# A change to a kernel

A Trainium2 kernel in Tile. Each change is traced through the code before it is run; then its result is given, and at the end why.

## The inputs

From the reference program:

~~~python
D_MODEL = 2048
BATCH = 1
SEQ = 512
DEPTH = 1
DEC_BATCH = 8
DEC_SEQ = 4
PAST_LEN = 1024
PAGE_SIZE = 128
N_BRANCH = 4
BRANCH_W = D_MODEL // N_BRANCH
CHUNK = 128
A_GROUPS = 4
A_GDIM = BRANCH_W // A_GROUPS
CONV_W = 31
H_C = 4
HD = BRANCH_W // H_C
Q_BLOCK = 128
FORGET_BIAS = 3.0
N_MEM = 256
H_M = 4
HD_M = BRANCH_W // H_M
IN_COLS = 12 * BRANCH_W + H_C + N_BRANCH * D_MODEL
ALPHA = (2 * DEPTH) ** 0.25
BETA = (8 * DEPTH) ** -0.25
LN_EPS = 1e-5
kernel_name = 'hybrid_gated_fox_gmlp_conv_step'
_first_inputs = setup_inputs
_narrow_inputs = setup_inputs
~~~

The reference program's inputs, by name, type and shape:

~~~text
x_prompt: float32 [1, 512, 2048]
x_sample: float32 [8, 4, 2048]
mem_prompt: float32 [1, 256, 2048]
cache_k: float32 [1, 80, 128, 4, 128]
cache_v: float32 [1, 80, 128, 4, 128]
cache_logf: float32 [1, 80, 128, 4]
cache_mem_k: float32 [1, 8, 256, 4, 128]
cache_mem_v: float32 [1, 8, 256, 4, 128]
state_conv: float32 [1, 8, 30, 512]
page_table: int32 [8, 8]
w_in: float32 [1, 2048, 14340]
w_mem_k: float32 [1, 2048, 512]
w_mem_v: float32 [1, 2048, 512]
ln_v_g: float32 [1, 512]
ln_v_b: float32 [1, 512]
w_s: float32 [1, 4, 128, 128]
b_s: float32 [1, 4, 128]
w_dw: float32 [1, 31, 512]
b_dw: float32 [1, 512]
ln_c_g: float32 [1, 512]
ln_c_b: float32 [1, 512]
w_pw: float32 [1, 512, 512]
b_pw: float32 [1, 512]
b_f: float32 [1, 4]
w_branch: float32 [1, 4, 512, 2048]
w_out: float32 [1, 2048, 2048]
ln_g: float32 [1, 2048]
ln_b: float32 [1, 2048]
~~~

## The kernel

This version passes the check below. Parts that the changes do not touch are left out, as marked.

~~~python
from contextlib import ExitStack
import concourse.bass as bass
import concourse.tile as tile
from concourse import mybir
from concourse._compat import with_exitstack
F32 = mybir.dt.float32
F32R = mybir.dt.float32r
I32 = mybir.dt.int32
AF = mybir.ActivationFunctionType
ALU = mybir.AluOpType
AX = mybir.AxisListType
D = 2048
BW = 512
KT = D // 128
HALF = 272
NB = 8
NPG = 8
# ... lines 18 to 21 left out
U_A, V_A, G_A, A_B, B_B, G_B, Q_C, K_C, V_C, F_C = [i * BW for i in range(10)]
G_C = F_C + 4
Q_M = G_C + BW
G_M = Q_M + BW
GATE = G_M + BW
class Side:
# ... lines 28 to 36 stand in the diff
        while self.post:
            self.post.pop(0)()
    def _run(self, c):
# ... lines 40 to 43 left out
    def step(self, n):
        n = list(n)
        for i in range(max(n)):
            for c in range(2):
                if i < n[c] and self.q[c] and self._run(c):
                    n[c] = 0
# ... lines 50 to 55 left out
class Piece:
    def __init__(self, **kw):
        self.steps = (2, 1)
        self.after = None
        self.evac = None
        self.__dict__.update(kw)
@with_exitstack
def hybrid_step(ctx: ExitStack, tc: tile.TileContext, I, O):
    nc = tc.nc
    V, S, G, T, SP = nc.vector, nc.scalar, nc.gpsimd, nc.tensor, nc.sync
# ... lines 66 to 78 stand in the diff
        return big.tile(shape, dt, tag="s2", bufs=4, name=nm(n))
    def st(shape, dt=F32, n="st"):
        return big.tile(shape, dt, tag="st", bufs=8, name=nm(n))
    def ps():
        return ps_p.tile([128, 512], F32, tag="ps", name=nm("ps"))
    def accb():
        return acc_p.tile([128, 512], F32, tag="acc", name=nm("acc"))
    def ct(shape, dt=F32, n="c"):
        return const.tile(shape, dt, name=nm(n))
    w_in = I["w_in"][0]
# ... lines 89 to 92 left out
    memp = I["mem_prompt"][0]
    ck = I["cache_k"][0].rearrange("n p h d -> (n p) (h d)")
    cv = I["cache_v"][0].rearrange("n p h d -> (n p) (h d)")
    clf = I["cache_logf"][0].rearrange("n p h -> n (p h)")
    cmk = I["cache_mem_k"][0]
    cmv = I["cache_mem_v"][0]
    side = Side()
    ident = ct([128, 128], n="ident")
    caus = ct([128, 128], n="caus")
    blku = ct([32, 32], n="blku")
# ... lines 103 to 108 stand in the diff
    idx = big.tile([128, 64], I32, tag="ph", bufs=1, name="idx")
    stats = ct([128, 40], n="stats")
    bf8 = ct([8, 1], n="bf8")
    eps = ct([128, 1], n="eps")
    lf = ct([128, 5, 4], n="lf")
    cq = ct([128, 4, 4], n="cq")
    def tri(out, n, sign, op, fill):
        G.affine_select(out=out, in_=out, pattern=[[sign, n]], base=0, channel_multiplier=-sign,
                        compare_op=op, fill=fill)
    def consts_first():
        G.memset(ident, 0.0)
        G.affine_select(out=ident, in_=ident, pattern=[[-1, 128]], base=0, channel_multiplier=1,
                        compare_op=ALU.not_equal, fill=1.0)
    def consts_rest():
        pf = st([128, 1], n="pf")
        G.iota(pf, pattern=[[0, 1]], base=0, channel_multiplier=1, allow_small_or_imprecise_dtypes=True)
        G.dma_start(out=idx, in_=I["page_table"].rearrange("b g -> (b g)").partition_broadcast(128))
        G.memset(eps, EPS)
        V.memset(bf8, 0.0)
        G.dma_start(out=bf8[0:4], in_=I["b_f"].rearrange("o h -> h o"))
# ... lines 129 to 132 left out
        G.affine_select(out=blku, in_=blku, pattern=[[-4, 8], [0, 4]], base=0, channel_multiplier=1,
                        compare_op=ALU.is_ge, fill=0.0)
        V.tensor_copy(out=expd.rearrange("p (h y) -> p h y", h=4), in_=blku.unsqueeze(1).to_broadcast([32, 4, 32]))
        V.tensor_reduce(out=mhead, in_=ident.rearrange("p (h y) -> p h y", h=4), axis=AX.X, op=ALU.add)
        V.memset(ncr.bitcast(F32), 0.0)
        V.tensor_scalar(out=idx, in0=idx, scalar1=128.0, scalar2=pf, op0=ALU.mult, op1=ALU.add)
# ... lines 139 to 142 left out
        for _ in range(6):
# ... lines 144 to 146 left out
        V.tensor_scalar(out=mnew, in0=b[:, 0:32], scalar1=-1.0, scalar2=-NEG, op0=ALU.add, op1=ALU.mult)
        yield
    def t_cconv():
        w = s2([124, 128], n="wdwr")
        G.dma_start(out=w, in_=I["w_dw"][0].rearrange("j (c p) -> (j c) p", p=128))
        c = s2([16, 128], n="cstr")
        for i, k in enumerate(("b_dw", "ln_c_g", "ln_c_b", "b_pw")):
            G.dma_start(out=c[4 * i:4 * i + 4], in_=I[k].rearrange("o (c p) -> (o c) p", p=128))
        for _ in range(4):
            yield
        b = ps()
        T.transpose(b[:, 0:124], w, ident[0:124, 0:124])
        T.transpose(b[:, 128:144], c, ident[0:16, 0:16])
        t = big.tile([128, 140], F32, tag="ph", bufs=1, name="wdwc")
        V.tensor_copy(out=t[:, 0:124], in_=b[:, 0:124])
        V.tensor_copy(out=t[:, 124:140], in_=b[:, 128:144])
        B["wdw"] = t[:, 0:124].rearrange("p (j c) -> p j c", j=31)
        B["cst"] = t[:, 124:140]
        yield
    xhl = [None] * 4
    xraw, xsraw = [None] * 4, [None] * 4
    def x_load(kg):
        a = slot([128, 4, 512], n="xr")
        xraw[kg] = a
# ... lines 171 to 182 stand in the diff
    def split(hi, lo, src):
        S.activation(out=hi, in_=src, func=AF.Copy)
        V.tensor_tensor(out=lo, in0=src, in1=hi.bitcast(F32), op=ALU.subtract)
    def split_later(hi, lo, src, e=V):
        S.activation(out=hi, in_=src, func=AF.Copy)
        side.later(lambda: e.tensor_tensor(out=lo, in0=src, in1=hi.bitcast(F32), op=ALU.subtract))
    def x_make(kg, k):
        a, b = xraw[kg], xsraw[kg]
        if k == 0:
            xhl[kg] = (slot([128, 4, 2, HALF], F32R, n="xh"), slot([128, 4, 2, HALF], F32R, n="xl"))
        h, l = xhl[kg]
        for hf in range(2):
            p = ps()
            for j in range(2):
                T.transpose(p[:, j * 128:(j + 1) * 128], a[:, 2 * hf + j, k * 128:(k + 1) * 128], ident)
            T.transpose(p[:, 256:272], b[:, hf, k * 128:(k + 1) * 128], ident[0:16, 0:16])
# ... lines 199 to 208 stand in the diff
            p.st[c] = [accb() for _ in p.parts]
# ... lines 210 to 225 stand in the diff
            p.later = evac_col(p, 0)
    def evac_col(p, c):
        return [p.fn(c, i, p.st[c][i][:, 0:hi - lo]) for i, (lo, hi) in enumerate(p.parts)]
    def std_evac(p):
        for f in p.later + evac_col(p, 1):
            if f:
# ... lines 232 to 243 stand in the diff
                    if done:
                        done()
                p.evac = ev
            pieces.append(p)
# ... lines 248 to 250 left out
    def add_proj(col, fn, done=None, **kw):
        for m in range(2):
            add_pair(w_in[:, col + m * 256:col + (m + 1) * 256], xmov,
                     lambda c, hf, a, m=m: fn(2 * m + c, hf, a), done if m == 1 else None, **kw)
    def tcols(j):
        return j // 2, (j % 2) * 128
    B = {}
    def blk(n):
        B[n] = slot([128, 4, 2, HALF], n=n)
        return B[n]
    def lazy(n):
        return B[n] if n in B else blk(n)
    tasks = {}
    def ev_qc(c, hf, a):
        S.activation(out=lazy("qc")[:, c, hf, :], in_=a, func=AF.Copy, scale=QS)
    def ev_kc(c, hf, a):
        V.tensor_copy(out=lazy("kc")[:, c, hf, :], in_=a)
    def ev_vc(c, hf, a):
        S.activation(out=lazy("vcT")[:, c, hf, :], in_=a, func=AF.Copy)
    def tok_major(src, j, bank):
        n = 32 if j == 4 else 128
        if j == 4:
            sm = s2([128, 4, 32], n="sm")
            G.tensor_copy(out=sm.rearrange("p c (x y) -> p c x y", x=2), in_=src[:, :, :, 256:272])
        for c in range(4):
            if j == 4:
                i = sm[:, c, :]
            else:
                hf, o = tcols(j)
                i = src[:, c, hf, o:o + 128]
            T.transpose(bank[0:n, c * 128:(c + 1) * 128], i, ident)
# ... lines 282 to 290 left out
    def t_vtok():
        B["vt"] = slot([128, 4, 512], n="vt")
        for j in range(5):
            n = 32 if j == 4 else 128
            b = ps()
            tok_major(B["vcT"], j, b)
            d = vsC if j == 4 else B["vt"][:, j, :]
            V.tensor_copy(out=d, in_=b[0:n])
# ... lines 299 to 308 stand in the diff
        for kt in range(KT):
            for mp in range(2):
                for hf in range(2):
                    T.matmul(out=p.acc[hf][0:8, 0:HALF], lhsT=p.w[:, kt, :],
# ... lines 313 to 322 left out
        V.tensor_copy(out=zs, in_=zf[:, :, 256:272])
# ... lines 324 to 336 left out
        V.tensor_scalar(out=a, in0=z, scalar1=-1.0, scalar2=None, op0=ALU.mult)
        V.tensor_tensor(out=a, in0=a, in1=z, op=ALU.max)
        S.activation(out=e, in_=a, func=AF.Exp, scale=-1.0)
        V.tensor_scalar(out=u, in0=e, scalar1=1.0, scalar2=None, op0=ALU.add)
        S.activation(out=l, in_=u, func=AF.Ln)
        yield
        V.tensor_scalar(out=m, in0=u, scalar1=1.0, scalar2=None, op0=ALU.is_equal)
        V.tensor_scalar(out=a, in0=u, scalar1=-1.0, scalar2=None, op0=ALU.add)
        V.tensor_tensor(out=a, in0=a, in1=m, op=ALU.add)
        V.reciprocal(out=a, in_=a)
        V.tensor_tensor(out=l, in0=l, in1=a, op=ALU.mult)
        V.tensor_tensor(out=l, in0=l, in1=m, op=ALU.add)
        V.tensor_tensor(out=l, in0=l, in1=e, op=ALU.mult)
        V.tensor_scalar(out=z, in0=z, scalar1=0.0, scalar2=None, op0=ALU.min)
        V.tensor_tensor(out=lf, in0=z, in1=l, op=ALU.subtract)
        SP.dma_start(out=O["lfp"].rearrange("(j p) h -> p j h", p=128), in_=lf[:, 0:4, :])
        SP.dma_start(out=O["lfs"], in_=lf[0:32, 4, :])
# ... lines 354 to 359 left out
        lv = lf[:, 0:4, :].rearrange("p j h -> p (j h)")
        T.matmul(out=b[:, 0:16], lhsT=tt[:, 0:128], rhs=lv, start=True, stop=True)
        T.matmul(out=b[:, 16:32], lhsT=tt[:, 128:256], rhs=lv, start=True, stop=True)
        tot = st([128, 4, 4], n="tot")
        V.tensor_copy(out=cq.rearrange("p j h -> p (j h)"), in_=b[:, 0:16])
        V.tensor_copy(out=tot.rearrange("p j h -> p (j h)"), in_=b[:, 16:32])
# ... lines 366 to 374 left out
        V.tensor_scalar(out=nt, in0=b[0:4], scalar1=-1.0, scalar2=None, op0=ALU.mult)
# ... lines 376 to 385 left out
        V.tensor_reduce(out=nmx[:, 0:groups], in_=P, axis=AX.X, op=ALU.max, negate=True)
# ... lines 387 to 393 left out
    def t_attn_c():
        q, k, vt = B["qc"], B["kc"], B["vt"]
        jobs = [(h, qt) for h in range(4) for qt in range(4)]
        Ps, PTs = {}, {}
# ... lines 398 to 416 left out
        def st_t(h, qt):
# ... lines 418 to 422 left out
            PT = s2([128, 512], n="PT")
            S.activation(out=PT[:, 0:n], in_=b[:, 0:n], func=AF.Copy)
            PTs[h, qt] = PT
        def st_v(h, qt):
            hf, o = tcols(qt)
            PT = PTs.pop((h, qt))
# ... lines 429 to 434 left out
        for i in range(n + 2):
# ... lines 436 to 440 left out
            if 0 <= i - 1 < n:
                st_t(*jobs[i - 1])
                yield
# ... lines 444 to 572 stand in the diff
                T.transpose(b[:, pg * 128:(pg + 1) * 128], L[:, o:o + 128], ident)
            for pg in range(pc):
                d = PT[:, kc * pc + pg, :, 0:16].rearrange("p b (h t) -> p b h t", h=4)
                i = b[:, pg * 128:(pg + 1) * 128].rearrange("p (h b t) -> p b h t", h=4, b=8)
                if pg % 2:
                    V.tensor_copy(out=d, in_=i)
                else:
                    S.activation(out=d, in_=i, func=AF.Copy)
# ... lines 581 to 587 stand in the diff
        def final(g, Oa):
            b = ps()
# ... lines 590 to 597 left out
        for i, (g, pg) in enumerate(vo):
            if pg == 0:
                ob = ps()
            vr = vl.pop(i)
# ... lines 602 to 682 stand in the diff
            mem["k"] = [s2([128, 512], n="mk") for _ in range(2)]
            for j in range(2):
                S.activation(out=mem["k"][j], in_=mem["a", 0, j], func=AF.Copy)
                SP.dma_start(out=O["mkp"][j * 128:(j + 1) * 128], in_=mem["k"][j])
# ... lines 687 to 698 left out
    def t_attn_m():
        q, mkv = B["qm"], B["mkv"]
        jobs = [(h, hf) for h in range(4) for hf in range(2)]
        Ps, PTs = {}, {}
# ... lines 703 to 740 left out
    def ev_gate(n, br, wait=()):
        tmp = {}
        def fn(c, hf, a):
            if br not in B:
                side.finish(*[tasks[t] for t in wait])
                B[br] = (slot([128, 4, 2, HALF], F32R, n="bh"), slot([128, 4, 2, HALF], F32R, n="bl"))
            if c % 2 == 0 and hf == 0:
                tmp[0] = kt_t([128, 2, 2, HALF], n="sg")
            sg = tmp[0][:, c % 2, hf, :]
            S.activation(out=sg, in_=a, func=AF.Sigmoid)
            V.tensor_tensor(out=sg, in0=a, in1=sg, op=ALU.mult)
            def rest():
                V.tensor_tensor(out=sg, in0=sg, in1=B[n][:, c, hf, :], op=ALU.mult)
                split(B[br][0][:, c, hf, :], B[br][1][:, c, hf, :], sg)
            return rest
        return fn
    hacc = [None] * 4
    def add_gates(i, br, first, afters=None):
        for m in range(8):
            sgs = {}
            def ev_sig(c, hf, a, sgs=sgs):
                if not sgs:
                    sgs[0] = kt_t([128, 2, 2, HALF], n="gs")
                S.activation(out=sgs[0][:, c, hf, :], in_=a, func=AF.Sigmoid)
            def ev_prod(c, hf, a, sgs=sgs, m=m):
                mt = 2 * m + c
                if hacc[mt // 4] is None:
                    hacc[mt // 4] = slot([128, 4, 2, HALF], n="h")
                hd = hacc[mt // 4][:, mt % 4, hf, :]
                s = sgs[0][:, c, hf, :]
                if first:
                    V.tensor_tensor(out=hd, in0=a, in1=s, op=ALU.mult)
                else:
                    V.tensor_tensor(out=s, in0=a, in1=s, op=ALU.mult)
                    G.tensor_tensor(out=hd, in0=hd, in1=s, op=ALU.add)
            col = GATE + i * D + m * 256
            add_pair(w_in[:, col:col + 256], xmov, ev_sig, after=afters if m == 7 else None)
            add_pair(w_branch[i, :, m * 256:(m + 1) * 256], [lambda: flat(B[br])], ev_prod)
    def ev_va(c, hf, a):
        S.activation(out=lazy("va")[:, c, hf, :], in_=a, func=AF.Gelu_apprx_tanh)
    def ev_ua(c, hf, a):
        S.activation(out=lazy("ua")[:, c, hf, :], in_=a, func=AF.Gelu_apprx_tanh)
    def t_a():
# ... lines 784 to 786 left out
        lng, lnb = cA[:, 1024:1536], cA[:, 1536:2048]
        wsS = cA[0:32, 2048:2176].rearrange("p (g b t) -> p g b t", g=4, b=8)
# ... lines 789 to 800 stand in the diff
        for j in range(5):
            n = 32 if j == 4 else 128
            b = ps()
            tok_major(B["va"], j, b)
            V.bn_stats(out=stt[0:n, j], in_=b[0:n])
# ... lines 806 to 811 stand in the diff
        yield
        for j in (4, 0, 1, 2, 3):
            n = 32 if j == 4 else 128
            d = vs if j == 4 else vt[:, j]
# ... lines 816 to 825 left out
        V.tensor_copy(out=wsT, in_=b)
        yield
        rep = s2([128, 32], n="rep")
        V.tensor_copy(out=rep.rearrange("p (b t) -> p b t", b=8), in_=ident[:, 0:4].unsqueeze(1).to_broadcast([128, 8, 4]))
        b = ps()
        T.matmul(out=b[0:32, 0:512], lhsT=rep, rhs=wsT, start=True, stop=True)
        w4 = s2([32, 4, 4], n="w4")
        V.tensor_copy(out=w4, in_=b[0:32, 0:512].rearrange("p (g t) -> p g t", g=4)[:, :, 0:4])
# ... lines 834 to 855 left out
        V.tensor_tensor(out=t, in0=b[:, 0:128].rearrange("p (g b t) -> p g b t", g=4, b=8),
                        in1=bsb[:, :, 0:4].unsqueeze(2).to_broadcast([128, 4, 8, 4]), op=ALU.add)
        uv = u[:, :, :, 256:272]
        V.tensor_tensor(out=uv, in0=t.rearrange("p g (x b) t -> p g x (b t)", x=2), in1=uv, op=ALU.mult)
        yield
    def ev_ab(c, hf, a):
        S.activation(out=lazy("ab")[:, c, hf, :], in_=a, func=AF.Copy)
# ... lines 863 to 868 left out
        S.activation(out=sg, in_=a, func=AF.Sigmoid)
        ab = B["ab"][:, c, hf, :]
        V.tensor_tensor(out=B["hb"][:, c, 30 + hf * 256:30 + (hf + 1) * 256], in0=ab[:, 0:256], in1=sg[:, 0:256],
                        op=ALU.mult)
        V.tensor_tensor(out=B["hs"][:, c, 4 * hf:4 * hf + 4, 30:34],
                        in0=ab[:, 256:272].rearrange("p (b t) -> p b t", b=4),
                        in1=sg[:, 256:272].rearrange("p (b t) -> p b t", b=4), op=ALU.mult)
    def t_b():
        hb, hs = B["hb"], B["hs"]
        wdw, cst = B["wdw"], B["cst"]
# ... lines 879 to 897 left out
        S.activation(out=o, in_=b[0:30], func=AF.Copy)
        SP.dma_start(out=O["cvp"], in_=o)
# ... lines 900 to 975 left out
        S.activation(out=sg, in_=a, func=AF.Sigmoid)
        V.tensor_tensor(out=lazy("gb")[:, c, hf, :], in0=a, in1=sg, op=ALU.mult)
# ... lines 978 to 981 left out
        V.scalar_tensor_tensor(out=o, in0=a, scalar=B["cst"][:, 12 + c:13 + c], in1=B["gb"][:, c, hf, :], op0=ALU.add,
                               op1=ALU.mult)
# ... lines 984 to 994 left out
    def fin_x(g, j):
        def go():
            t = fin["x", g, j] = slot([128, D], n="xa")
            if j == 2:
                SP.dma_start(out=t[0:32], in_=xs)
            else:
                SP.dma_start(out=t, in_=xp[(2 * g + j) * 128:(2 * g + j + 1) * 128])
            if "st" not in fin:
                fin["st"] = slot([128, 3, 8, 6], n="fst")
        return go
    def fin_p(k):
        def go():
            fin[k] = slot([128, D], n=k)
            SP.dma_start(out=fin[k], in_=I[k][0].partition_broadcast(128))
        return go
# ... lines 1010 to 1032 left out
    def t_ln(g):
# ... lines 1034 to 1051 left out
        for j in js:
            n, mv, r = par[j]
            x = fin["x", g, j]
            for q in range(4):
# ... lines 1056 to 1067 left out
                else:
                    SP.dma_start(out=d, in_=xq)
                for _ in range(4 - g):
                    yield 1
# ... lines 1072 to 1111 stand in the diff
        add_pair(I["w_pw"][0][:, m * 256:(m + 1) * 256], [lambda: flat(B["yhl"])],
                 lambda c, hf, a, m=m: ev_pw(2 * m + c, hf, a))
    add_gates(1, "brB", False, [h_split(0), h_split(1), h_split(2), None])
    marks["out"] = len(pieces)
# ... lines 1116 to 1133 stand in the diff
        for i, p in enumerate(pieces):
            p.i = i
        nload, nconv = 0, 0
        def load():
            nonlocal nload
            pieces[nload].load(pieces[nload])
            nload += 1
        def conv():
# ... lines 1142 to 1169 stand in the diff
                mm_k(pieces[i], pieces[i].mov(), c, k)
            side.flush()
            if j == 11:
# ... lines 1173 to 1187 stand in the diff
                p.after()
        pieces[-1].evac()
        side.finish(*side.q[0])
        side.finish(*[g for q in side.q for g in list(q)])
# ... lines 1192 to 1198 left out
def kernel(**inputs):
# ... lines 1200 to 1210 left out
    for i, shape in enumerate(_OUTS):
        outs.append(nc.dram_tensor(f"out_{i}_dram", shape, _mybir.dt.float32, kind="ExternalOutput").ap())
# ... lines 1213 to 1231 left out
~~~

## The check

Each version is built for the chip and then run in the instruction-level simulator with its race detector on. The run must end, and the outputs must be finite and agree with the reference within bounds. A version can fail by a data race, a semaphore race, a deadlock, NaN or inf, wrong values, a read of memory that it has not written, or a refusal by the build. The simulator fills memory that was never written with NaN and refuses most reads of bytes that still belong to an earlier tile. Tile gives a tile its slot at its first write; tiles of one tag take their slots in the order in which the code first writes them, while other ready work may be reordered; a deadlock over slots is found when the kernel is built.

## Change 1, to the kernel above

~~~diff
--- before.py
+++ after.py
@@ -28,9 +28,14 @@
     def __init__(self):
         self.q = ([], [])
         self.post = []
+        self.vec = None
     def add(self, gen, chain):
         self.q[chain].append(gen)
         return gen
+    def vector(self, n):
+        for _ in range(n):
+            if self.vec and next(self.vec, self) is self:
+                self.vec = None
     def later(self, f):
         self.post.append(f)
     def flush(self):
@@ -66,13 +71,14 @@
     const = ctx.enter_context(tc.tile_pool(name="const", bufs=1))
     big = ctx.enter_context(tc.tile_pool(name="big", bufs=1))
     acc_p = ctx.enter_context(tc.tile_pool(name="acc", bufs=4, space=bass.MemoryType.PSUM))
+    dram = ctx.enter_context(tc.tile_pool(name="dram", bufs=1, space=bass.MemoryType.DRAM))
     ps_p = ctx.enter_context(tc.tile_pool(name="ps", bufs=4, space=bass.MemoryType.PSUM))
     cnt = [0]
     def nm(p):
         cnt[0] += 1
         return f"{p}{cnt[0]}"
     def slot(shape, dt=F32, n="slot"):
-        return big.tile(shape, dt, tag="slot", bufs=17, name=nm(n))
+        return big.tile(shape, dt, tag="slot", bufs=18, name=nm(n))
     def kt_t(shape, dt=F32, n="kt"):
         return big.tile(shape, dt, tag="kt", bufs=3, name=nm(n))
     def s2(shape, dt=F32, n="s2"):
@@ -103,6 +109,7 @@
     expd = ct([32, 128], n="expd")
     mnew = ct([128, 32], n="mnew")
     mhead = ct([128, 4], n="mhead")
+    cqr = ct([128, 1], n="cqr")
     vsC = ct([64, 512], n="vsC")[32:64]
     ncr = ct([128, 256], F32R, n="ncr")
     nsel = ct([128, 2, 4], F32R, n="nsel")
@@ -171,12 +178,12 @@
         if kg:
             SP.dma_start(out=a, in_=xp[:, kg * 512:(kg + 1) * 512].rearrange("(j p) c -> p j c", p=128))
             return
-        p = pieces[0]
-        p.raw = big.tile([128, 4, 256], F32, tag="raw", bufs=3, name=nm("raw"))
+        for p in pieces[0:2]:
+            p.raw = big.tile([128, 2, 256], F32, tag="raw", bufs=5, name=nm("raw"))
         for k in range(4):
             SP.dma_start(out=a[:, :, k * 128:(k + 1) * 128],
                          in_=xp[:, k * 128:(k + 1) * 128].rearrange("(j p) c -> p j c", p=128))
-            SP.dma_start(out=p.raw[:, k], in_=p.src[k * 128:(k + 1) * 128])
+            SP.dma_start(out=pieces[k // 2].raw[:, k % 2], in_=w_in[k * 128:(k + 1) * 128, Q_C:Q_C + 256])
     def xs_load(kg):
         xsraw[kg] = kt_t([16, 2, 512], n="xsr")
         SP.dma_start(out=xsraw[kg], in_=xs[:, kg * 512:(kg + 1) * 512].rearrange("(j p) c -> p j c", p=16))
@@ -199,10 +206,10 @@
             split(h[:, k, hf, :], l[:, k, hf, :], p[:, 0:HALF])
     pieces = []
     def std_load(p):
-        p.raw = big.tile([128, 4, 256], F32, tag="raw", bufs=3, name=nm("raw"))
+        p.raw = big.tile([128, 2, 256], F32, tag="raw", bufs=5, name=nm("raw"))
         SP.dma_start(out=p.raw, in_=p.src.rearrange("(k p) c -> p k c", p=128))
     def std_conv(p):
-        p.w = big.tile([128, 2, 4, 256], F32R, tag="whl", bufs=3, name=nm("whl"))
+        p.w = big.tile([128, 2, 2, 256], F32R, tag="whl", bufs=4, name=nm("whl"))
         split_later(p.w[:, 0], p.w[:, 1], p.raw, G if marks["dw"] <= p.i < marks["pw"] else V)
     def mm_k(p, mv, c, k):
         if p.first and k == 0:
@@ -210,16 +217,17 @@
         for wp, mp in ((0, 0), (0, 1), (1, 0)):
             for i, (lo, hi) in enumerate(p.parts):
                 T.matmul(out=p.st[c][i][:, 0:hi - lo], lhsT=p.w[:, wp, k, c * 128:(c + 1) * 128],
-                         rhs=mv[mp][:, k, lo:hi], start=p.first and k == 0 and wp == 0 and mp == 0,
-                         stop=p.last and k == 3 and wp == 1)
+                         rhs=mv[mp][:, p.k0 + k, lo:hi], start=p.first and k == 0 and wp == 0 and mp == 0,
+                         stop=p.last and k == 1 and wp == 1)
     def std_mm(p):
         mv = p.mov()
+        n = p.steps
+        if marks["dw"] <= p.i < marks["pw"] and pieces[p.i - 1].last:
+            n = (n[0], 0)
+        side.step(n)
+        side.vector(rate(p.i))
         for c in range(2):
-            n = p.steps
-            if c == 0 and marks["dw"] <= p.i < marks["pw"] and pieces[p.i - 1].last:
-                n = (n[0], 0)
-            side.step(n)
-            for k in range(4):
+            for k in range(2):
                 mm_k(p, mv, c, k)
             side.flush()
         if p.last:
@@ -232,12 +240,12 @@
                 f()
     def add_pair(src, movs, fn, done=None, parts=((0, HALF), (HALF, 2 * HALF)), steps=(2, 1), after=None):
         s = {}
-        n = len(movs)
+        n = 2 * len(movs)
         for g in range(n):
-            p = Piece(src=src[g * 512:(g + 1) * 512], mov=movs[g], first=g == 0, last=g == n - 1, st=s, fn=fn,
-                      load=std_load, conv=std_conv, mm=std_mm, parts=parts, steps=steps)
-            if after:
-                p.after = after[g]
+            p = Piece(src=src[g * 256:(g + 1) * 256], mov=movs[g // 2], k0=2 * (g % 2), first=g == 0, last=g == n - 1,
+                      st=s, fn=fn, load=std_load, conv=std_conv, mm=std_mm, parts=parts, steps=steps)
+            if after and g % 2:
+                p.after = after[g // 2]
             if p.last:
                 def ev(p=p):
                     std_evac(p)
@@ -299,10 +307,10 @@
             SP.dma_start(out=O["vs"] if j == 4 else O["vp"][j * 128:(j + 1) * 128], in_=d)
             yield
     def f_load(p):
-        p.raw = big.tile([128, 16, 4], F32, tag="raw", bufs=3, name=nm("raw"))
+        p.raw = big.tile([128, 16, 4], F32, tag="raw", bufs=5, name=nm("raw"))
         SP.dma_start(out=p.raw, in_=w_in[:, F_C:F_C + 4].rearrange("(k p) c -> p k c", p=128))
     def f_conv(p):
-        p.w = big.tile([128, 16, 8], F32R, tag="whl", bufs=3, name=nm("whl"))
+        p.w = big.tile([128, 16, 8], F32R, tag="whl", bufs=4, name=nm("whl"))
         split(p.w[:, :, 0:4], p.w[:, :, 4:8], p.raw)
     def f_mm(p):
         p.acc = [accb(), accb()]
@@ -444,129 +452,161 @@
             if i < n:
                 st_s(*jobs[i])
                 yield
-    PGS = ((7, 6, 5, 4, 3, 2, 1, 0), (7, 6, 5, 4))
-    def t_decode(q, npg, load_k, load_v, fox):
+    qscr = {k: dram.tile([32, 512], F32, name="q" + k) for k in ("qc", "qm")}
+    S_ = {}
+    def t_qtok(k):
+        b = ps()
+        tok_major(B[k], 4, b)
+        yield
+        t = s2([32, 512], n="qt")
+        V.tensor_copy(out=t, in_=b[0:32])
+        SP.dma_start(out=qscr[k], in_=t)
+        if k == "qc":
+            side.vec = v_scores()
+        yield
+    def v_scores():
+        batches = [("qc", b, NPG) for b in range(3)] + [("qm", b, 2) for b in range(8)] + \
+                  [("qc", b, NPG) for b in range(3, 8)]
+        S_["qc"] = kt_t([128, 1056], n="L")
+        kr = kt_t([128, 2, 512], n="kr")
+        qb = slot([128, 4, 512], n="qb")
+        pages = [(k, b, pg, i) for i, (k, b, n) in enumerate(batches) for pg in range(n)]
+        done = {"qc": 0, "qm": 0}
+        def load_page(n):
+            if n < len(pages):
+                k, b, pg, _ = pages[n]
+                if k == "qc":
+                    gpage(kr[:, n % 2], ck, b, pg)
+                else:
+                    SP.dma_start(out=kr[:, n % 2], in_=cmk[b, pg * 128:(pg + 1) * 128].rearrange("p h d -> p (h d)"))
+        def load_q(i, t):
+            if i < len(batches):
+                k, b, _ = batches[i]
+                r = b * 4 + t
+                SP.dma_start(out=qb[:, t], in_=qscr[k][r:r + 1].rearrange("o c -> (o c)").partition_broadcast(128))
+        load_page(0)
+        for t in range(4):
+            load_q(0, t)
+        for _ in range(24):
+            yield
+        for n, (k, b, pg, i) in enumerate(pages):
+            if k == "qm" and k not in S_:
+                S_[k] = s2([128, 256], n="Lm")
+            for t in range(4):
+                for h in range(4):
+                    o = pg * 128 + h * 32 + b * 4 + t
+                    junk = S_["junk"] if "junk" in S_ else S_.setdefault("junk", ct([128, 128], n="junk"))
+                    V.tensor_tensor_reduce(out=junk, in0=kr[:, n % 2, h * 128:(h + 1) * 128],
+                                           in1=qb[:, t, h * 128:(h + 1) * 128], op0=ALU.mult, op1=ALU.add, scale=1.0,
+                                           scalar=0.0, accum_out=S_[k][:, o:o + 1])
+                    yield
+                if t == 0:
+                    load_page(n + 1)
+                if t == 0 and pg == 0 and i:
+                    load_q(i, 3)
+                if t and pg == batches[i][2] - 1:
+                    load_q(i + 1, t - 1)
+            if pg == batches[i][2] - 1:
+                done[k] += 1
+                if done[k] == 8:
+                    tasks["d" + k] = side.add(t_decode(k), 0)
+    def t_new():
+        while any(tasks["f"] in c for c in side.q):
+            yield
+        L = S_["qc"]
+        prep = kt_t([128, 1088], n="prep")
+        b = ps()
+        T.matmul(out=b[:, 0:4], lhsT=expd, rhs=lf[0:32, 4, :], start=True, stop=True)
+        t4 = st([128, 4], n="t4")
+        V.tensor_tensor(out=t4, in0=b[:, 0:4], in1=mhead, op=ALU.mult)
+        V.tensor_reduce(out=cqr, in_=t4, axis=AX.X, op=ALU.add)
+        nl = prep[0:32, 0:128]
+        V.tensor_scalar(out=nl.rearrange("p (h y) -> p h y", h=4),
+                        in0=lf[0:32, 4, :].unsqueeze(2).to_broadcast([32, 4, 32]), scalar1=-1.0, scalar2=None,
+                        op0=ALU.mult)
+        qn = prep[:, 128:256].rearrange("p (h y) -> p h y", h=4)
+        kn = prep[:, 256:384].rearrange("p (h y) -> p h y", h=4)
+        for d, sr in ((qn, B["qc"]), (kn, B["kc"])):
+            V.tensor_copy(out=d.rearrange("p h (x y) -> p h x y", x=2), in_=sr[:, :, :, 256:272])
+        yield
+        b = ps()
+        T.matmul(out=b[:, 0:32], lhsT=nl, rhs=blku, start=True, stop=False)
+        for h in range(4):
+            T.matmul(out=b[32 * h:32 * h + 32, 0:32], lhsT=qn[:, h], rhs=kn[:, h], start=False, stop=True)
+        V.scalar_tensor_tensor(out=L[:, NPG * 128:NPG * 128 + 32], in0=b[:, 0:32], scalar=cqr, in1=mnew, op0=ALU.add,
+                               op1=ALU.add)
+        yield
+    def t_bias():
+        L = S_["qc"]
+        idxl = st([64, 1], I32, n="idxl")
+        G.dma_start(out=idxl, in_=I["page_table"].rearrange("b (g o) -> (b g) o", o=1))
+        gl = s2([64, 512], n="gl")
+        G.indirect_dma_start(out=gl, out_offset=None, in_=clf,
+                             in_offset=bass.IndirectOffsetOnAxis(ap=idxl[:, 0:1], axis=0))
+        prep = kt_t([128, 1088], n="prep")
+        ts = prep[:, 0:256]
+        G.memset(ts, 1.0)
+        tri(ts[:, 0:128], 128, -1, ALU.is_gt, 0.0)
+        for _ in range(3):
+            yield 1
+        b = ps()
+        for h in range(4):
+            T.transpose(b[:, h * 64:(h + 1) * 64], gl.rearrange("p (s h) -> p h s", h=4)[:, h, :], ident[0:64, 0:64])
+        lp, ls = prep[:, 256:512], prep[:, 512:768]
+        V.tensor_copy(out=lp, in_=b[:, 0:256])
+        lpv, lsv = [t.rearrange("p (y g) -> p g y", g=NPG) for t in (lp, ls)]
+        V.memset(lsv[:, NPG - 1], 0.0)
+        for g in range(NPG - 2, -1, -1):
+            V.tensor_tensor(out=lsv[:, g], in0=lsv[:, g + 1], in1=lpv[:, g + 1], op=ALU.add)
+        yield 1
+        b = ps()
+        T.matmul(out=b[:, 0:256], lhsT=ts[:, 0:128], rhs=lp, start=True, stop=False)
+        T.matmul(out=b[:, 0:256], lhsT=ts[:, 128:256], rhs=ls, start=False, stop=True)
+        lv = L[:, 0:NPG * 128].rearrange("p (g y t) -> p g y t", g=NPG, t=4)
+        V.tensor_tensor(out=lv, in0=lv,
+                        in1=b[:, 0:256].rearrange("p (y g) -> p g y", g=NPG).unsqueeze(3).to_broadcast([128, NPG, 32, 4]),
+                        op=ALU.add)
+        yield 1
+    def t_decode(k):
+        q, L = B[k], S_[k]
+        fox = k == "qc"
+        npg = NPG if fox else 2
+        nv = 2 if fox else 1
         pc = min(npg, 4)
-        nch = npg // pc
-        nk = pc * 128
-        hp = 4 // pc
-        tot = npg * 128 + (32 if fox else 0)
-        L = kt_t([128, tot], n="L")
-        Qz = kt_t([128, 1056], n="Qz")
-        G.memset(Qz, 0.0)
-        for g in range(2):
-            V.tensor_copy(out=Qz[:, g * 528:(g + 1) * 528].rearrange("p (b y) -> p b y", y=132)[:, :, 0:128]
-                          .rearrange("p b (h y) -> p b h y", h=4)[:, :, :, 0:4],
-                          in_=q[:, :, g, 256:272].rearrange("p h (b t) -> p b h t", b=4))
-        order = [(kc, b) for kc in range(nch) for b in range(8)]
-        loaded = {0: load_k(*order[0])}
-        bank = [None]
-        pend = []
-        def qk(kt, kc, b):
-            if b == 0:
-                bank[0] = ps()
-            for h in range(4):
-                T.matmul(out=bank[0][32 * h:32 * h + 32, 0:nk], lhsT=Qz[:, b * 128 + h * 32:b * 128 + h * 32 + 32],
-                         rhs=kt[:, h, :], start=b == 0, stop=b == 7)
-            if b == 7:
-                V.tensor_copy(out=L[:, kc * nk:(kc + 1) * nk], in_=bank[0][:, 0:nk])
-        for i, (kc, b) in enumerate(order):
-            if i + 1 < len(order):
-                loaded[i + 1] = load_k(*order[i + 1])
-            kr = loaded.pop(i)
-            kt = (slot if pc == 4 else kt_t)([128, 4, nk], n="KT")
-            for h0 in range(0, 4, hp):
-                tb = ps()
-                for x in range(hp):
-                    for pg in range(pc):
-                        o = x * nk + pg * 128
-                        T.transpose(tb[:, o:o + 128], kr[:, pg, (h0 + x) * 128:(h0 + x + 1) * 128], ident)
-                kv = kt[:, h0:h0 + hp, :].rearrange("p h k -> p (h k)")
-                if (h0 // hp) % 2:
-                    V.tensor_copy(out=kv, in_=tb)
-                else:
-                    S.activation(out=kv, in_=tb, func=AF.Copy)
-                if pend and h0 == hp:
-                    qk(*pend.pop())
-                yield
-            pend.append((kt, kc, b))
-        yield 1
-        qk(*pend.pop())
-        yield 1
         if fox:
-            while "f" not in tasks or any(tasks["f"] in c for c in side.q):
-                yield 1
-            cqr = st([128, 1], n="cqr")
-            t4 = st([128, 4], n="t4")
-            b = ps()
-            T.matmul(out=b[:, 0:4], lhsT=expd, rhs=lf[0:32, 4, :], start=True, stop=True)
-            V.tensor_tensor(out=t4, in0=b[:, 0:4], in1=mhead, op=ALU.mult)
-            V.tensor_reduce(out=cqr, in_=t4, axis=AX.X, op=ALU.add)
-            yield
-            prep = slot([128, 2176], n="prep")
-            nl = prep[0:32, 0:128]
-            V.tensor_scalar(out=nl.rearrange("p (h y) -> p h y", h=4),
-                            in0=lf[0:32, 4, :].unsqueeze(2).to_broadcast([32, 4, 32]), scalar1=-1.0, scalar2=None,
-                            op0=ALU.mult)
-            qn = prep[:, 128:256].rearrange("p (h y) -> p h y", h=4)
-            kn = prep[:, 256:384].rearrange("p (h y) -> p h y", h=4)
-            for d, sr in ((qn, q), (kn, B["kc"])):
-                V.tensor_copy(out=d.rearrange("p h (x y) -> p h x y", x=2), in_=sr[:, :, :, 256:272])
-            yield 1
-            b = ps()
-            T.matmul(out=b[:, 0:32], lhsT=nl, rhs=blku, start=True, stop=False)
-            for h in range(4):
-                T.matmul(out=b[32 * h:32 * h + 32, 0:32], lhsT=qn[:, h], rhs=kn[:, h], start=False, stop=True)
-            V.scalar_tensor_tensor(out=L[:, npg * 128:tot], in0=b[:, 0:32], scalar=cqr, in1=mnew, op0=ALU.add,
-                                   op1=ALU.add)
-            yield
-            idxl = st([64, 1], I32, n="idxl")
-            G.dma_start(out=idxl, in_=I["page_table"].rearrange("b (g o) -> (b g) o", o=1))
-            gl = prep[0:64, 384:896]
-            G.indirect_dma_start(out=gl, out_offset=None, in_=clf,
-                                 in_offset=bass.IndirectOffsetOnAxis(ap=idxl[:, 0:1], axis=0))
-            tm = kt_t([128, 1024], F32R, n="tm")
-            ts_ = prep[:, 896:1024]
-            G.memset(ts_, 1.0)
-            tri(ts_, 128, -1, ALU.is_gt, 0.0)
-            G.memset(tm[:, 0:896].bitcast(F32), 1.0)
-            V.tensor_copy(out=tm[:, 896:1024], in_=ts_)
-            yield 1
-            b = ps()
-            for h in range(4):
-                T.transpose(b[:, h * 64:(h + 1) * 64], gl.rearrange("p (s h) -> p h s", h=4)[:, h, :], ident[0:64, 0:64])
-            lp = prep[:, 1024:1280].rearrange("p (h b g) -> p h b g", h=4, b=8)
-            S.activation(out=lp.rearrange("p h b g -> p (h b g)"), in_=b[:, 0:256], func=AF.Copy)
-            lr = slot([128, 2, 8, 128], F32R, n="lr")
-            for pg in range(8):
-                src = lp[:, :, :, pg].unsqueeze(3).to_broadcast([128, 4, 8, 4])
-                split_later(lr[:, 0, pg].rearrange("p (h b t) -> p h b t", b=8, h=4),
-                            lr[:, 1, pg].rearrange("p (h b t) -> p h b t", b=8, h=4), src)
-                if pg % 2:
-                    yield 1
-            yield 1
-            for kc in range(nch):
-                b = ps()
-                for pg in PGS[kc]:
-                    i = pg - 4 * kc
-                    w = 512 if i > 3 else (i + 1) * 128
-                    r = tm[:, 0:512] if i > 3 else tm[:, 512 + (3 - i) * 128:1024]
-                    for hl in range(2):
-                        T.matmul(out=b[:, 0:w], lhsT=lr[:, hl, pg], rhs=r, start=pg == PGS[kc][0] and hl == 0,
-                                 stop=pg == PGS[kc][-1] and hl == 1)
-                lv = L[:, kc * nk:(kc + 1) * nk]
-                V.scalar_tensor_tensor(out=lv, in0=b[:, 0:nk], scalar=cqr, in1=lv, op0=ALU.add, op1=ALU.add)
-                yield
+            yield from t_bias()
+        for kc in range(npg // pc):
+            b = ps()
+            for pg in range(pc):
+                o = (kc * pc + pg) * 128
+                T.transpose(b[:, pg * 128:(pg + 1) * 128], L[:, o:o + 128], ident)
+            d = L[:, kc * pc * 128:(kc + 1) * pc * 128]
+            if fox:
+                V.tensor_scalar(out=d, in0=b[:, 0:pc * 128], scalar1=cqr, scalar2=None, op0=ALU.add)
+            else:
+                V.tensor_copy(out=d, in_=b[:, 0:pc * 128])
             yield 1
         scale = softmax(L.rearrange("p (g n) -> p g n", g=1))
         yield 1
         scale()
         yield 1
-        PT = slot([128, npg, 8, 32], n="PTs")
+        vo = [(g, pg) for g in range(2) for pg in range(npg)]
+        vl = {}
+        def load_v(i):
+            if i < len(vo):
+                g, pg = vo[i]
+                vl[i] = slot([128, 4, 512], n="vr")
+                if fox:
+                    for j in range(4):
+                        gpage(vl[i][:, j], cv, 4 * g + j, pg)
+                else:
+                    SP.dma_start(out=vl[i], in_=cmv[4 * g:4 * g + 4, pg * 128:(pg + 1) * 128]
+                                 .rearrange("b p h d -> p b (h d)"))
+        for i in range(nv):
+            load_v(i)
+        PT = (slot if fox else s2)([128, npg, 8, 32], n="PTs")
         G.memset(PT[:, :, :, 16:32], 0.0)
-        vo = [(g, pg) for g in range(2) for pg in range(npg)]
-        vl = {i: load_v(*vo[i]) for i in range(2)}
-        for kc in range(nch):
+        for kc in range(npg // pc):
             b = ps()
             for pg in range(pc):
                 o = (kc * pc + pg) * 128
@@ -581,7 +621,7 @@
             yield 1
         if fox:
             b = ps()
-            T.transpose(b[0:32, 0:128], L[:, npg * 128:tot], ident)
+            T.transpose(b[0:32, 0:128], L[:, npg * 128:npg * 128 + 32], ident)
             PnT = s2([64, 128], n="PnT")[32:64]
             V.tensor_copy(out=PnT, in_=b[0:32, 0:128])
         yield 1
@@ -602,81 +642,58 @@
             for j in range(4):
                 T.matmul(out=ob[32 * j:32 * j + 32, :], lhsT=PT[:, pg, 4 * g + j, :], rhs=vr[:, j, :], start=pg == 0,
                          stop=pg == npg - 1)
-            if i + 2 < len(vo):
-                vl[i + 2] = load_v(*vo[i + 2])
+            load_v(i + nv)
             if ready and pg == 1:
                 final(*ready)
             if pg == npg - 1:
                 Oa = s2([128, 512], n="Oall")
                 V.tensor_copy(out=Oa, in_=ob)
                 ready = (g, Oa)
-            yield 1
-            yield 1
+            for _ in range(4 - nv):
+                yield 1
         final(*ready)
         yield
     def gpage(dst, src, b, pg):
         j = b * NPG + pg
         G.indirect_dma_start(out=dst, out_offset=None, in_=src,
                              in_offset=bass.IndirectOffsetOnAxis(ap=idx[:, j:j + 1], axis=0))
-    def gather_k(kc, b):
-        t = slot([128, 4, 512], n="kr")
-        for pg in range(4):
-            gpage(t[:, pg], ck, b, kc * 4 + pg)
-        return t
-    def gather_v(g, pg):
-        t = slot([128, 4, 512], n="vr")
-        for j in range(4):
-            gpage(t[:, j], cv, 4 * g + j, pg)
-        return t
-    def mload_k(kc, b):
-        t = slot([128, 2, 512], n="mkr")
-        SP.dma_start(out=t, in_=cmk[b].rearrange("(g p) h d -> p g (h d)", p=128))
-        return t
-    def mload_v(g, pg):
-        t = slot([128, 4, 512], n="mvr")
-        SP.dma_start(out=t, in_=cmv[4 * g:4 * g + 4, pg * 128:(pg + 1) * 128].rearrange("b p h d -> p b (h d)"))
-        return t
     def ev_qm(c, hf, a):
         S.activation(out=lazy("qm")[:, c, hf, :], in_=a, func=AF.Copy, scale=QS)
     mem = {}
     def m_load(p):
-        p.raw = big.tile([128, 2, 512], F32, tag="raw", bufs=3, name=nm("raw"))
-        SP.dma_start(out=p.raw, in_=p.src.rearrange("(k p) c -> p k c", p=128))
-        if p.wi == 0:
-            if p.kp == 0:
+        p.raw = big.tile([128, 512], F32, tag="raw", bufs=5, name=nm("raw"))
+        SP.dma_start(out=p.raw, in_=p.src)
+        if p.wi == 0 and p.kt % 2 == 0:
+            if p.kt == 0:
                 mem["ring"] = slot([128, 4, 2, 256], n="mr")
-            t = mem["ring"][:, p.kp % 4]
-            SP.dma_start(out=t, in_=memp[:, p.kp * 256:(p.kp + 1) * 256].rearrange("(j p) c -> p j c", p=128))
-            mem["r", p.kp] = t
+            t = mem["ring"][:, p.kt // 2 % 4]
+            SP.dma_start(out=t, in_=memp[:, p.kt * 128:(p.kt + 2) * 128].rearrange("(j p) c -> p j c", p=128))
+            mem["r"] = t
     def m_conv(p):
-        p.w = big.tile([128, 2, 2, 512], F32R, tag="whl", bufs=3, name=nm("whl"))
+        p.w = big.tile([128, 2, 512], F32R, tag="whl", bufs=4, name=nm("whl"))
         split_later(p.w[:, 0], p.w[:, 1], p.raw)
-        if p.wi == 0:
-            t = mem.pop(("r", p.kp))
+        if p.wi == 0 and p.kt % 2 == 0:
+            t = mem["ring"][:, p.kt // 2 % 4]
             b = ps()
             for k in range(2):
                 for j in range(2):
                     T.transpose(b[:, (2 * k + j) * 128:(2 * k + j + 1) * 128], t[:, j, k * 128:(k + 1) * 128], ident)
-            if p.kp == 0:
+            if p.kt == 0:
                 mem["T"] = slot([128, 2, 2, 512], F32R, n="mT")
-            m = mem["T"][:, p.kp % 2]
+            m = mem["T"][:, p.kt // 2 % 2]
             split_later(m[:, 0], m[:, 1], b)
-            mem["t", p.kp] = m
     def m_mm(p):
-        side.step(p.steps)
-        m = mem["t", p.kp]
-        if p.kp == 0:
+        side.step(p.steps if p.wi == 0 else (0, 0))
+        side.vector(rate(p.i) if p.wi == 0 else 0)
+        m = mem["T"][:, p.kt // 2 % 2]
+        if p.kt == 0:
             for j in range(2):
                 mem["a", p.wi, j] = accb()
-        for k in range(2):
-            for j in range(2):
-                for mp, wp in ((0, 0), (0, 1), (1, 0)):
-                    T.matmul(out=mem["a", p.wi, j], lhsT=m[:, mp, (2 * k + j) * 128:(2 * k + j + 1) * 128],
-                             rhs=p.w[:, wp, k, :], start=p.kp == 0 and k == 0 and mp == 0 and wp == 0,
-                             stop=p.kp == 7 and k == 1 and mp == 1)
+        for j in range(2):
+            for mp, wp in ((0, 0), (0, 1), (1, 0)):
+                T.matmul(out=mem["a", p.wi, j], lhsT=m[:, mp, (2 * (p.kt % 2) + j) * 128:(2 * (p.kt % 2) + j + 1) * 128],
+                         rhs=p.w[:, wp], start=p.kt == 0 and mp == 0 and wp == 0, stop=p.kt == 15 and mp == 1)
         side.flush()
-        if p.wi == 1:
-            mem.pop(("t", p.kp))
     def m_evac(p):
         if p.wi == 0:
             B["mkv"] = slot([128, 2048], n="mkv")
@@ -789,12 +806,8 @@
         SP.dma_start(out=cA[:, 512:1024], in_=I["b_s"].rearrange("o g t -> (o g t)").partition_broadcast(128))
         SP.dma_start(out=lng, in_=I["ln_v_g"][0].partition_broadcast(128))
         SP.dma_start(out=lnb, in_=I["ln_v_b"][0].partition_broadcast(128))
-        wr = s2([128, 4, 128], n="wsr")
-        SP.dma_start(out=wr, in_=I["w_s"][0].rearrange("g t s -> t g s"))
-        G.affine_select(out=wr, in_=wr, pattern=[[0, 4], [-1, 128]], base=0, channel_multiplier=1,
-                        compare_op=ALU.is_ge, fill=0.0)
         vt = slot([128, 4, 512], n="vta")
-        vs = s2([32, 512], n="vsa")
+        vs = kt_t([32, 512], n="vsa")
         stt = stats[:, 0:30].rearrange("p (j s) -> p j s", j=5)
         mv = stats[:, 30:40].rearrange("p (j s) -> p j s", j=5)
         V.memset(mv, 1.0)
@@ -806,6 +819,10 @@
             S.activation(out=vs if j == 4 else vt[:, j], in_=b[0:n], func=AF.Copy)
             V.bn_aggr(out=mv[0:n, j], in_=stt[0:n, j])
             yield
+        wr = s2([128, 4, 128], n="wsr")
+        SP.dma_start(out=wr, in_=I["w_s"][0].rearrange("g t s -> t g s"))
+        G.affine_select(out=wr, in_=wr, pattern=[[0, 4], [-1, 128]], base=0, channel_multiplier=1,
+                        compare_op=ALU.is_ge, fill=0.0)
         rstd = st([128, 5], n="rstd")
         S.activation(out=rstd, in_=mv[:, :, 1], func=AF.Sqrt, bias=eps)
         V.reciprocal(out=rstd, in_=rstd)
@@ -1072,40 +1089,42 @@
         for d, xq in behind:
             S.dma_start(out=d, in_=xq)
     def qc_done():
-        tasks["dk"] = side.add(t_decode(B["qc"], NPG, gather_k, gather_v, True), 0)
+        side.add(t_qtok("qc"), 1)
     def kc_done():
         tasks["ko"] = side.add(t_kout(), 1)
+        side.add(t_new(), 1)
     def vc_done():
         tasks["vt"] = side.add(t_vtok(), 1)
         tasks["ac"] = side.add(t_attn_c(), 1)
     def qm_done():
-        tasks["dm"] = side.add(t_decode(B["qm"], 2, mload_k, mload_v, False), 0)
+        side.add(t_qtok("qm"), 0)
     add_proj(Q_C, ev_qc, qc_done)
-    fp = Piece(load=f_load, conv=f_conv, mm=f_mm)
+    fp = Piece(load=f_load, conv=f_conv, mm=f_mm, last=True)
     fp.evac = lambda: f_evac(fp)
     pieces.append(fp)
     add_proj(K_C, ev_kc, kc_done)
     add_proj(V_C, ev_vc, vc_done)
-    add_proj(Q_M, ev_qm)
-    for kp in range(8):
+    add_proj(Q_M, ev_qm, qm_done)
+    for kt in range(KT):
         for wi, w in enumerate(("w_mem_k", "w_mem_v")):
-            p = Piece(load=m_load, conv=m_conv, mm=m_mm, wi=wi, kp=kp, src=I[w][0][kp * 256:(kp + 1) * 256])
-            if kp == 7:
+            p = Piece(load=m_load, conv=m_conv, mm=m_mm, wi=wi, kt=kt, last=kt == KT - 1, src=I[w][0][kt * 128:(kt + 1) * 128])
+            if kt == KT - 1:
                 p.evac = lambda p=p: m_evac(p)
             pieces.append(p)
-    marks = {"qm": len(pieces) - 16}
-    add_proj(V_A, ev_va, lambda: tasks.__setitem__("a", side.add(t_a(), 1)))
+    marks = {}
+    add_proj(V_A, ev_va, lambda: tasks.__setitem__("a", side.add(t_a(), 0)))
     add_proj(U_A, ev_ua, lambda: B.__setitem__("ua_done", 1))
-    add_proj(G_C, ev_gate("qc", "brC", ("dk", "ac")))
-    add_gates(2, "brC", True)
-    add_proj(G_M, ev_gate("qm", "brM", ("dm", "am")))
+    add_proj(G_A, ev_gate("ua", "brA", ("a",)))
+    marks["gates"] = len(pieces)
+    add_gates(0, "brA", True)
+    add_proj(G_M, ev_gate("qm", "brM", ("am", "dqm")))
     add_gates(3, "brM", False)
     marks["conv"] = len(pieces)
     add_proj(A_B, ev_ab)
     add_proj(B_B, ev_bb, lambda: tasks.__setitem__("b", side.add(t_b(), 1)))
-    marks["dw"] = len(pieces) + 4
-    add_proj(G_A, ev_gate("ua", "brA", ("a",)))
-    add_gates(0, "brA", False)
+    marks["dw"] = len(pieces) + 8
+    add_proj(G_C, ev_gate("qc", "brC", ("ac", "dqc")))
+    add_gates(2, "brC", False)
     add_proj(G_B, ev_gb)
     marks["pw"] = len(pieces)
     for m in range(2):
@@ -1116,18 +1135,19 @@
     for g in range(2):
         for m in range(8):
             add_pair(w_out[:, m * 256:(m + 1) * 256], hmov, ev_out(g), done_out(g, m), parts=OPARTS[g:g + 1], steps=(1, 1))
+    def rate(i):
+        return 5
     at = {
-        marks["qm"]: qm_done,
         marks["conv"]: lambda: side.add(t_cconv(), 1),
         marks["pw"]: lambda: side.finish(tasks["b"]),
         marks["out"]: h_split(3),
-        marks["out"] + 1: fin_x(0, 0),
-        marks["out"] + 2: fin_x(0, 1),
-        marks["out"] + 3: fin_x(0, 2),
-        marks["out"] + 8: fin_p("ln_g"),
-        marks["out"] + 12: fin_p("ln_b"),
-        marks["out"] + 22: fin_x(1, 0),
-        marks["out"] + 26: fin_x(1, 1),
+        marks["out"] + 2: fin_x(0, 0),
+        marks["out"] + 4: fin_x(0, 1),
+        marks["out"] + 6: fin_x(0, 2),
+        marks["out"] + 16: fin_p("ln_g"),
+        marks["out"] + 24: fin_p("ln_b"),
+        marks["out"] + 44: fin_x(1, 0),
+        marks["out"] + 52: fin_x(1, 1),
     }
     with tc.manual_schedule():
         n = len(pieces)
@@ -1142,28 +1162,31 @@
             nonlocal nconv
             pieces[nconv].conv(pieces[nconv])
             nconv += 1
-            while nload < min(nconv + 2, n):
+            while nload < min(nconv + 4, n):
                 load()
         consts_first()
         xs_load(0)
         x_load(0)
-        nload = 1
+        nload = 2
         for kg in (1, 2):
             xs_load(kg)
             x_load(kg)
             load()
-        seq = [(i, k) for i in range(4) for k in range(4)]
-        p = pieces[0]
-        p.w = big.tile([128, 2, 4, 256], F32R, tag="whl", bufs=3, name=nm("whl"))
-        nconv = 1
+        seq = [(i, k) for i in range(8) for k in range(2)]
+        nconv = 2
+        for p in pieces[0:2]:
+            p.w = big.tile([128, 2, 2, 256], F32R, tag="whl", bufs=4, name=nm("whl"))
+        def first(k):
+            p = pieces[k // 2]
+            split(p.w[:, 0, k % 2], p.w[:, 1, k % 2], p.raw[:, k % 2])
         x_make(0, 0)
-        split(p.w[:, 0, 0], p.w[:, 1, 0], p.raw[:, 0])
+        first(0)
         x_load(3)
         for j, (i, k) in enumerate(seq):
             if j + 1 < len(seq):
-                x_make(*seq[j + 1])
+                x_make((j + 1) // 4, (j + 1) % 4)
             if j < 3:
-                split(p.w[:, 0, j + 1], p.w[:, 1, j + 1], p.raw[:, j + 1])
+                first(j + 1)
             if k == 1:
                 conv()
             for c in range(2):
@@ -1173,15 +1196,15 @@
                 consts_rest()
             if j == 3:
                 xs_load(3)
-        pieces[3].later = evac_col(pieces[3], 0)
+        pieces[7].later = evac_col(pieces[7], 0)
         tasks["mn"] = side.add(t_mnew(), 1)
-        for i in range(4, n):
+        for i in range(8, n):
             p = pieces[i]
             if i and pieces[i - 1].evac:
                 pieces[i - 1].evac()
             if i in at:
                 at[i]()
-            while nconv <= min(i + 2, n - 1):
+            while nconv <= min(i + 3, n - 1):
                 conv()
             p.mm(p)
             if p.after:
~~~

### Trace

1. Hunks in order.
- `Side` gains `vec` and `vector(n)`.
- A DRAM pool appears, and tag `slot` goes from 17 to 18 buffers.
- A const `cqr` is added.
- `raw` becomes 5 x [128,2,256] and `whl` 4 x [128,2,2,256]. `x_load`, `std_load`, `std_conv`, `mm_k`, `std_mm` and `add_pair` follow with two k tiles per piece; `f_load` and `f_conv` change only their `bufs`.
- Decode scores move from TensorE to `v_scores` through DRAM scratch `qscr`. `t_qtok`, `t_new` and `t_bias` are new and `t_decode` is rewritten.
- The `m_*` functions use one k tile per piece.
- In `t_a`, `vs` moves to tag `kt` and `wr` is loaded later.
- Branch order becomes A, M, conv, C. Marks, `at` and the prologue follow.

2. Space. `slot` grows by one 8704 B buffer. `raw` goes from 12288 to 10240 B and `whl` from 24576 to 16384 B. `junk` adds 512 B and `cqr` a padded word. The net change is about -1 KiB, so no space refusal comes from these pools.

3. Piece loop. `add_pair` gives `n = 2 * len(movs)` with `k0=2 * (g % 2)`. Piece 0 covers k tiles 0,1, piece 1 covers 2,3, piece 7 covers tiles 2,3 of `movs[3]`. `start` is set once at the first piece, wp=mp=0, k=0; `stop` comes at the last piece, k=1, wp=1. The prologue writes `pieces[k // 2].raw[:, k % 2]` and `first(k)` reads the same index. `seq` has 16 entries with i=0..7, and `x_make((j + 1) // 4, (j + 1) % 4)` matches. The indices agree.

4. Does `v_scores` write every column that is read? `o = pg*128 + h*32 + b*4 + t` covers 1024 columns for qc and 256 for qm; `t_new` writes columns 1024..1055. `kr[:, n % 2]` is reloaded at t==0 of the previous page, when that half is finished. `load_q(i + 1, t - 1)` overwrites a query row only after its products are issued, and row 3 is reloaded at t==0 of the next batch. All operands of the reduce are in SBUF. Coverage is complete.

5. Is `qscr["qm"]` read before it is written? Piece numbers: Q_C 0..15, f 16, K_C 17..32, V_C 33..48, Q_M 49..64, mem 65..96, V_A 97..112, U_A 113..128, G_A 129..144, gates(0) 145..224 (8 x 10), G_M 225..240, gates(3) 241..320. Then `marks["conv"]` = 321, with A_B 321..336, B_B 337..352, and G_C from 353. `side.vec` is set at about piece 18. The first qm query load comes after about 24 + 23*16 + 8 = 400 yields, or 80 vector calls. Mem pieces call only when `wi == 0`, so that is near piece 113. `qm_done` runs at piece 65 and its task is two steps long. The write comes first.

6. Tag `kt` has 3 buffers, with `L` and `kr` held for long. `t_new`'s `prep`, `t_a`'s `vs`, and `sg` or `gs` take the third in turn. `side.finish` of task "a" precedes the first `sg`, and `gs` of pair m is consumed by `ev_prod` before pair m+1. In `t_bias`, `kr` is already dead. No shortage shows in the printed lines.

7. Which reads outlive their old place? `gpage` reads `idx[:, j:j + 1]`, and `idx` is `tag="ph", bufs=1`. `t_cconv` creates `wdwc` with `tag="ph", bufs=1` as well. The old order had `add_proj(G_C, ev_gate("qc", "brC", ("dk", "ac")))` before `marks["conv"]`, which forced the paged decode to finish before `t_cconv` was added. The new G_C stands after A_B and B_B, so that force is gone. What remains is timing.

8. When does the qc decode begin? Yields in `v_scores`: 24 + 80 pages * 16 = 1304, so the 1305th `next` adds it, which is call 261 at rate 5. Starting at piece 18, pieces 18..64 give 47 calls, mem 16, leaving 198 from piece 97, which ends at piece 294. `side.step` stands before `side.vector`, so the first decode step is at piece 295. The body of `_run` is left out; `step` sets `n[c] = 0` on a true result, which fits `yield 1` meaning one step per piece.

9. Decode by piece: `t_bias` takes 295..299, the two bias chunks 300,301, softmax 302,303. V loads 0 and 1 both come at 304, the PT chunks at 304,305, and `PnT` at 306. Item i of `vo` then runs at 307 + 2i, since `range(4 - nv)` is two. `load_v(i + nv)` gathers item 15 at i=13, which is piece 333.

10. `t_cconv` is added at i=321 to chain 1, with one step per piece. Its four yields take pieces 321..324, so at 325 it emits `V.tensor_copy(out=t[:, 0:124], in_=b[:, 0:124])`, the first write of `wdwc`. At 325 the decode is at i=9, which gathers item 11. Items 12 to 15 still read `idx` afterwards. Shifting the start by one or two pieces does not close a gap of eight.

11. The consequence. `wdwc` can take the only `ph` slot once every reader of `idx` is done, including gathers for items 12..15 emitted later. `tc.manual_schedule()` keeps VectorE in the written order, so the waiting copy holds every later Vector instruction, among them projection evacuations. Later projection matmuls on TensorE need the `lo` half of their weights, which `split_later` writes on VectorE behind the copy, and the PV matmuls behind them free the `vr` slots. The copy waits for gathers that can only complete beyond it.

12. Could the late gathers avoid waiting on VectorE? Eighteen slots might let some issue early. Yet `hacc` (4 slots), the x halves (8), `qc`, `ab`, `PT`, `vr` and others fill the tag heavily, so a `vr` slot depends on earlier matmuls. The exact count is not fully printed; the slot inversion on `ph` stands in any case.

13. Weighing. Indices, coverage and DRAM order hold. The fault met first is the single `ph` buffer taken by `wdwc` while paged V gathers still need `idx`. It follows from program order and so appears at build as a slot deadlock, ahead of any simulated value. The remaining doubt is the hidden `_run`: with two decode steps per piece the gathers would end before piece 325. The forecast is a deadlock.

Verdict before the run: it deadlocks (chance of passing: 13 in 100).

### Result

The version deadlocked.

~~~text
DeadlockException: Deadlock detected!
Tile raw1270_12673 (needed by I-12674, InstDMACopy from kernel.py::210) is waiting for a slot of tag 'raw' of pool 'big' (bufs=5); all of that tag's slots are held by raw1247_12447, raw1257_12506, raw1259_12535, raw1263_12582, raw1265_12611.
Tile wdwc_12643 (needed by I-12644, InstTensorCopy from kernel.py::168) is waiting for a slot of tag 'ph' of pool 'big' (bufs=1); all of that tag's slots are held by idx_79.
If the tiles on a line above must be live at the same time, raise bufs= for their tag or give some of them another tag.
  line 1251, in kernel: with _tile.TileContext(nc) as tc:
~~~

## Trying a fix

Steps 7 to 11 of the trace found this fault: `wdwc_12643` waits for the one `ph` slot, held by `idx_79`, and `raw1270_12673` only queues behind it. A repair must keep `idx` beyond `wdwc`; `const` does so for 256 B, less than a second `ph` buffer.

~~~diff
--- before.py
+++ after.py
@@ -114,5 +114,5 @@
     ncr = ct([128, 256], F32R, n="ncr")
     nsel = ct([128, 2, 4], F32R, n="nsel")
-    idx = big.tile([128, 64], I32, tag="ph", bufs=1, name="idx")
+    idx = ct([128, 64], I32, n="idx")
     stats = ct([128, 40], n="stats")
     bf8 = ct([8, 1], n="bf8")
~~~

With `idx` in its own constant tile, the late V gathers and the first write of `wdwc` no longer share a slot, so the copy can proceed. The constants grow by 256 B per partition, inside the roughly 1 KiB that step 2 found free. The remaining risk is slot pressure that this deadlock hid: `slot` looks nearly full around the PV loop, and the allocations of `t_b` are left out. No other printed tile uses `ph`, so a pass is likely. Chance of passing: 80 in 100.

The patched version passed the check.

The run confirms that the fault was the one `ph` slot shared by `idx` and `wdwc`, and that the slot pressure named as a risk does not stop the build. The try said that a repair must keep `idx` beyond `wdwc`. That is too strict, since finishing the paged decode before `t_cconv` is added would also remove this conflict, at the price of more order. It does not show which piece writes `wdwc` first; the patched version was not run on a chip. The patch cures the fault and adds no order. It gives up only 256 B per partition and no part of the change. A second `ph` buffer would be another place to mend.

## Why change 1 failed

The rule comes from the statement of the check: a tile gets its slot at its first write. With `bufs=1`, the next tile of the tag therefore waits for the last reader of the one before. In the passing kernel `ev_gate("qc", "brC", ("dk", "ac"))` finished the paged decode, and with it every `gpage` read of `idx`, before `marks["conv"]` added `t_cconv`. In the new order `t_cconv` writes `wdwc` while V gathers are still to be emitted, so the copy waits for reads that stand after it in the code.

On a chip. The build stops while the instructions are being ordered, so no program exists and nothing reaches a chip.

The trace in hindsight. Steps 7 to 10 decided it, and their numbers recount: 1304 yields, the 1305th `next` on call 261, decode from piece 295, item 15 gathered at 333, `wdwc` first written at 325.

Steps 8 and 9 rest on the left-out `_run` body, and step 12 leaves the `slot` count open. The runs bear out that gathers come after `wdwc`. They show neither the exact piece nor the edge that holds the gathers. The patched version keeps the rest of the change, so the `qscr` order of step 5 and the `kt` order of step 6 pass the check too.

To carry over. When pieces are reordered and two tiles share a tag with `bufs=1`, find the last reader of the older tile and the first write of the newer in the new order. Where the last reader would otherwise wait for that write or for work behind it, it must be emitted before that write, through a `finish` or by any other order that the code fixes. Where it is not, give the two tiles separate slots. With more buffers the same holds, under the same condition, between a tile and the one whose slot it takes over.
